# A change to a kernel

A Trainium2 kernel in raw Bass. Each change is traced through the code before it is run; then its result is given, and at the end why.

## The inputs

From the reference program:

~~~python
D_MODEL = 1024
BATCH = 1
SEQ = 256
DEPTH = 1
DEC_BATCH = 8
DEC_SEQ = 16
PAST_LEN = 256
CHUNK = 64
META = 16
HEAD_DIM = 64
MIX_WIDTH = D_MODEL
FOX_WIDTH = MIX_WIDTH // 2
FOX_HEADS = FOX_WIDTH // HEAD_DIM
DIFF_WIDTH = MIX_WIDTH - FOX_WIDTH
DIFF_HEADS = DIFF_WIDTH // (2 * HEAD_DIM)
N_IN = 3 * FOX_WIDTH + FOX_HEADS + 3 * DIFF_WIDTH
SPLITS = [int(i) for i in np.cumsum([FOX_WIDTH, FOX_WIDTH, FOX_WIDTH, FOX_HEADS, DIFF_WIDTH, DIFF_WIDTH, DIFF_WIDTH])[:-1]]
ROPE_THETA = 10000.0
Q_BLOCK = 128
N_EXPERTS = 32
TOP_K = 4
D_FF = D_MODEL
SWIGLU_LIMIT = 7.0
SWIGLU_ALPHA = 1.702
MOE_BLOCK = 128
RMS_EPS = 1e-6
FORGET_BIAS_INIT = 3.0
GAIN_NOISE = 0.01
LAMBDA_STD = 0.1
ROUTER_BIAS_STD = 0.01
BIAS_STD = 0.01
kernel_name = 'fox_diff_hybrid_stream_step'
F32 = jnp.float32
_drawn_inputs = setup_inputs
def setup_inputs(seed: int = 0) -> dict:
    key = jax.random.key(seed)
    ks = iter(jax.random.split(key, 32))
    def normal(shape, scale=1.0):
        return scale * jax.random.normal(next(ks), shape, F32)
    def gain(shape):
        return 1.0 + GAIN_NOISE * normal(shape)
    return {
        'x_prompt': normal((BATCH, SEQ, D_MODEL)),
        'x_sample': normal((DEC_BATCH, DEC_SEQ, D_MODEL)),
        'cache_fox_k': normal((DEPTH, DEC_BATCH, PAST_LEN, FOX_HEADS, HEAD_DIM)),
        'cache_fox_v': normal((DEPTH, DEC_BATCH, PAST_LEN, FOX_HEADS, HEAD_DIM)),
        'cache_fox_logf': jax.nn.log_sigmoid(FORGET_BIAS_INIT + normal((DEPTH, DEC_BATCH, PAST_LEN, FOX_HEADS))),
        'cache_diff_k': normal((DEPTH, DEC_BATCH, PAST_LEN, DIFF_HEADS, 2 * HEAD_DIM)),
        'cache_diff_v': normal((DEPTH, DEC_BATCH, PAST_LEN, DIFF_HEADS, 2 * HEAD_DIM)),
        'meta_tokens': normal((META, D_MODEL)),
        'attn_norm': gain((DEPTH, D_MODEL)),
        'w_in': normal((DEPTH, D_MODEL, N_IN), D_MODEL ** -0.5),
        'b_forget': FORGET_BIAS_INIT + normal((DEPTH, FOX_HEADS), 0.1),
        'fox_q_norm': gain((DEPTH, HEAD_DIM)),
        'fox_k_norm': gain((DEPTH, HEAD_DIM)),
        'diff_q_norm': gain((DEPTH, HEAD_DIM)),
        'diff_k_norm': gain((DEPTH, HEAD_DIM)),
        'lambda_q1': normal((DEPTH, HEAD_DIM), LAMBDA_STD),
        'lambda_k1': normal((DEPTH, HEAD_DIM), LAMBDA_STD),
        'lambda_q2': normal((DEPTH, HEAD_DIM), LAMBDA_STD),
        'lambda_k2': normal((DEPTH, HEAD_DIM), LAMBDA_STD),
        'diff_out_norm': gain((DEPTH, 2 * HEAD_DIM)),
        'w_out': normal((DEPTH, MIX_WIDTH, D_MODEL), MIX_WIDTH ** -0.5),
        'ffn_norm': gain((DEPTH, D_MODEL)),
        'w_router': normal((DEPTH, D_MODEL, N_EXPERTS), D_MODEL ** -0.5),
        'b_router': normal((DEPTH, N_EXPERTS), ROUTER_BIAS_STD),
        'w_gate_up': normal((DEPTH, N_EXPERTS, D_MODEL, 2 * D_FF), D_MODEL ** -0.5),
        'b_gate_up': normal((DEPTH, N_EXPERTS, 2 * D_FF), BIAS_STD),
        'w_down': normal((DEPTH, N_EXPERTS, D_FF, D_MODEL), D_FF ** -0.5),
        'b_down': normal((DEPTH, N_EXPERTS, D_MODEL), BIAS_STD),
    }
def setup_inputs(seed=0):
    import zlib
    import numpy as np
    out = dict(_drawn_inputs(seed))
    spreads = {}
    factors = {'fox_q_norm': 8.0,
     'fox_k_norm': 5.135,
     'diff_k_norm': 3.351,
     'b_gate_up': 8.0,
     'b_down': 8.0}
    for name, (base, spread) in spreads.items():
        noise = np.random.default_rng([zlib.crc32(name.encode()), seed]).standard_normal(out[name].shape)
        drawn = base * np.exp(spread * noise) if base else spread * noise
        out[name] = __import__('jax').numpy.asarray(drawn.astype(out[name].dtype))
    for name, factor in factors.items():
        out[name] = (out[name] * factor).astype(out[name].dtype)
    return out
~~~

## The kernel

This version passes the check below. Parts that the changes do not touch are left out, as marked.

~~~python
import concourse.bass as bass
from concourse import mybir
from contextlib import ExitStack
F32 = mybir.dt.float32
I32 = mybir.dt.int32
U32 = mybir.dt.uint32
ACT = mybir.ActivationFunctionType
ALU = mybir.AluOpType
AX = mybir.AxisListType
D = 1024
META, SEQ, BATCH_D, NEW, PAST = 16, 256, 8, 16, 256
HD = 64
FOX_H, DIFF_H = 8, 4
W = 512
E, TOPK, FF = 32, 4, 1024
P = 128
# ... lines 17 to 24 left out
SLOTS = 64
PAIRS = E // 2
CHUNKS_OVER = 3 * P // SLOTS - 1
PIECES = 24
RING = 16
# ... lines 30 to 42 left out
    before = ((i[:, None] < i[None, :]) * 1.0).astype(np.float32)
    c["ones"] = np.ones((P, P))
    c["iota"] = np.tile(np.arange(64.0), (P, 1))
# ... lines 46 to 67 left out
def build(nc, io, out):
    ctx = ExitStack()
    with ctx:
# ... lines 71 to 73 left out
        banks = [psum[:, 512 * i:512 * (i + 1)] for i in range(8)]
        def sem(name):
            return ctx.enter_context(nc.semaphore(name))
        def at(off, n):
            return arena[:, off:off + n]
        def at3(off, a, b):
            return at(off, a * b).rearrange("p (a b) -> p a b", a=a)
        def slot(s, n=1):
            return at(s * PIECE_W, n * PIECE_W)
        base = RING * PIECE_W
        C = {}
# ... lines 85 to 104 left out
        stat = at(take(48), 48)
# ... lines 106 to 108 left out
        oT = at3(hn0, 8, 3 * P)
# ... lines 110 to 119 left out
        assert a0 + 15328 <= 53200
        t0 = a0 + 11392
        sq = at(t0, 512)
        zn = at(t0 + 512, 512)
        zg = at(t0 + 1024, 512)
        zo = [at(t0 + 1536 + 512 * i, 512) for i in range(2)]
        rb = at(t0 + 2560, 512)
        gains = at3(t0 + 3072, 4, HD)
        lamv = at3(t0 + 3328, 4, HD)
        rot = at(t0 + 3584, 256).rearrange("p (t c h) -> p t c h", t=4, c=2)
        ss8 = at3(t0 + 3840, 2, 8)
# ... lines 131 to 138 left out
        x2n = at3(a0 + 3072, 3, D)
# ... lines 140 to 146 left out
        bdn_rows = rows
        gT = at(a0 + 13312, 384)
        gTb = gT
        sel = [at3(a0 + 13696 + 768 * i, 3, P) for i in range(2)]
        selg = [at3(a0 + 13696 + 768 * i + 384, 3, P) for i in range(2)]
        rt = at(a0 + 13696, 512)
        bgu_rows = at(hn0, 2 * FF)
        RK = at3(lf0, 3, E)
        GT = at3(lf0 + 96, 3, E)
        M = at3(lf0 + 192, 3, E)
        pRK = [at3(hn0 + 2336 + 16 * i, 3, 2) for i in range(2)]
        pG = [at3(hn0 + 2336 + 16 * i + 8, 3, 2) for i in range(2)]
# ... lines 159 to 161 left out
        own_e = [at(hn0 + 2544 + 128 * i, P) for i in range(2)]
        before = at(hn0 + 2800, P)
        ovf = at(hn0 + 2928, 80)
        ovo = at(hn0 + 3008, 80)
        ovm = at(hn0 + 3088, 16)
        junk2 = act
        ident = C["ident"]
# ... lines 169 to 172 left out
        s_x = [sem(f"s_x{t}") for t in range(4)]
        s_win = [sem(f"s_win{b}") for b in range(6)]
        s_wout = sem("s_wout")
        ring_in = [sem(f"ring_in{i}") for i in range(RING)]
        s_ck, s_cv = [sem("s_ck0"), sem("s_ck1")], [sem("s_cv0"), sem("s_cv1")]
        s_v3 = [sem("s_v3_0"), sem("s_v3_1")]
        s_lfc, s_lfn, s_lfout = sem("s_lfc"), sem("s_lfn"), sem("s_lfout")
        s_store = [sem("s_store0"), sem("s_store1")]
# ... lines 181 to 186 stand in the diff
        sq_done, ms_done, rt_done, xn_done = sem("sq_done"), sem("ms_done"), sem("rt_done"), sem("xn_done")
        vec_T, gcol_done, xT_done, hnT_a, hnT_v = sem("vec_T"), sem("gcol_done"), sem("xT_done"), sem("hnT_a"), sem("hnT_v")
        z_done, z_sq, z_ms, z_rt, z_read, z_out, z_copied = [sem(n) for n in
            ("z_done", "z_sq", "z_ms", "z_rt", "z_read", "z_out", "z_copied")]
        z_scaled, z_T, zT_copied, ff_done = sem("z_scaled"), sem("z_T"), sem("zT_copied"), sem("ff_done")
        gain_ready, zero_ready, meta_v = sem("gain_ready"), sem("zero_ready"), sem("meta_v")
        lg_v, lg_a, lf_ready, lam_v, lam_a, comb_ready = [sem(n) for n in
            ("lg_v", "lg_a", "lf_ready", "lam_v", "lam_a", "comb_ready")]
        kc_T, kc_v, kc_a, kc_g = sem("kc_T"), sem("kc_v"), sem("kc_a"), sem("kc_g")
        scored, maxed, exped, normed, turned, turn_copied, mixed, mix_copied = [sem(n) for n in
            ("scored", "maxed", "exped", "normed", "turned", "turn_copied", "mixed", "mix_copied")]
        d_sq, d_sum, d_ms, d_rt, d_done = sem("d_sq"), sem("d_sum"), sem("d_ms"), sem("d_rt"), sem("d_done")
        o_done, y_added, h_sq, h_ms, h_rt, h_n = [sem(n) for n in ("o_done", "y_added", "h_sq", "h_ms", "h_rt", "h_n")]
        h_T, hT_a, hT_v, logit_done, top_done, gate_done, route_done = [sem(n) for n in
            ("h_T", "hT_a", "hT_v", "logit_done", "top_done", "gate_done", "route_done")]
        rank_done, table_done, g_T, gT_copied, bd_done = [sem(n) for n in
            ("rank_done", "table_done", "g_T", "gT_copied", "bd_done")]
        sel_ready, selT_done, selT_copied, xg_done, xg_a, xg_v, piece_done = [sem(n) for n in
            ("sel_ready", "selT_done", "selT_copied", "xg_done", "xg_a", "xg_v", "piece_done")]
# ... lines 206 to 222 stand in the diff
            return banks[7] if units[u][3] == 0 else banks[4 + len(wide_before(u)) % 2]
        def is_n(x):
            return x[1] != "v"
        def is_o(x):
# ... lines 227 to 229 left out
        def free_zo(eng, u, o):
            before = o_before(u, o % 2)
# ... lines 232 to 239 left out
        def last_of(bi):
            return max(i for i, x in enumerate(units) if x[0] == bi) + 1
        def o_before(u, parity):
            return [i for i in range(u) if is_o(units[i]) and upto(is_o, i) % 2 == parity]
        def stores_on(u, parity):
            return sum(1 for i in o_before(u, parity) if is_st(units[i]))
# ... lines 246 to 256 left out
        NA = len(att)
# ... lines 258 to 260 left out
        NT = len(turns)
# ... lines 262 to 303 left out
        def _(sp):
# ... lines 305 to 342 left out
            for u, (bi, kind, g, t) in enumerate(units):
# ... lines 344 to 348 left out
                if kind == "k":
                    sp.wait_ge(z_out, upto(is_n, u + 1))
                    sp.dma_start(dst, zo[upto(is_o, u) % 2][rows_of(u)]).then_inc(s_store[upto(is_o, u) % 2], 16)
                elif kind == "v":
                    sp.wait_ge(z_copied, u + 1 - upto(is_n, u + 1))
                    src = V[:, t - 1, g] if t in (1, 2) else zo[upto(is_o, u) % 2][rows_of(u)]
                    which = s_vout if t in (1, 2) else s_store[upto(is_o, u) % 2]
                    sp.dma_start(dst, src).then_inc(which, 16)
                if u == 0:
# ... lines 358 to 364 stand in the diff
                            sp.dma_start(slot(s).rearrange("p (k n) -> p k n", k=2),
                                         io["w_out"][0, 2 * P * s:2 * P * (s + 1)].rearrange("(k p) n -> p k n", p=P)
                                         ).then_inc(s_wout, 16)
                    else:
                        for n_ in (2 * bi - 4, 2 * bi - 3):
                            sp.dma_start(slot(n_ + LEAD), piece_src(0, n_)).then_inc(ring_in[n_ + LEAD], 16)
            for i in range(2):
                sp.wait_ge(s_store[i], 16 * stores_on(NU, i))
# ... lines 373 to 406 left out
            def refill(it, j):
                q = (j + RING) % (2 * PIECES)
                sp.wait_ge(piece_done, it * (2 * PIECES) + (j + 1))
                pair = it * 2 + (2 if j + RING >= 2 * PIECES else 0) + q // PIECES
# ... lines 411 to 418 left out
            def over(p, r, at_):
                sp.wait_ge(piece_done, at_(PIECES, 0))
                for q in range(PIECES):
                    s, _, use = over_slot(q)
# ... lines 423 to 432 left out
        def _(g_):
            steps = [0]
            def link(ins):
                steps[0] += 1
                ins.then_inc(g_step, 1)
                g_.wait_ge(g_step, steps[0])
# ... lines 439 to 441 left out
            for u, (bi, kind, g, t) in enumerate(units):
# ... lines 443 to 452 left out
                g_.wait_ge(z_scaled, upto(is_n, u + 1))
                free_zo(g_, u, o)
                nc.gpsimd.tensor_tensor(ov, zv, cos, ALU.mult)
                nc.gpsimd.tensor_tensor(bv[:, :, 0], zv[:, :, 1], sin, ALU.mult)
                link(nc.gpsimd.tensor_tensor(bv[:, :, 1], zv[:, :, 0], sin, ALU.mult))
                nc.gpsimd.tensor_tensor(ov[:, :, 0], ov[:, :, 0], bv[:, :, 0], ALU.subtract)
                nc.gpsimd.tensor_tensor(ov[:, :, 1], ov[:, :, 1], bv[:, :, 1], ALU.add).then_inc(z_out, 1)
            g_.wait_ge(zT_copied, upto(is_n, NU))
            for s in range(2 * BATCH_D):
                b, g = s // 2, s % 2
                if s < 2:
                    nc.gpsimd.tensor_copy(kTc[g][:, :, PAST:PAST + META], kT[g][:, :, 0:META])
                else:
                    g_.wait_ge(scored, s_unit[s - 2] + 1)
                nc.gpsimd.tensor_copy(kTc[g][:, :, META + PAST:], kT[g][:, :, NKEY_P + NEW * b:NKEY_P + NEW * (b + 1)]
                                      ).then_inc(kc_g, 1)
                if g == 0:
                    if b == 0:
                        g_.wait_ge(maxed, 2 * FOX_H)
                    else:
                        g_.wait_ge(scored, s_unit[s - 2] + 1)
# ... lines 474 to 476 left out
            def build_sel(u, pair, at_, r=None):
                n0 = [0]
                def lk(ins):
                    n0[0] += 1
                    ins.then_inc(p_step, 1)
# ... lines 482 to 501 stand in the diff
                for u in range(2):
                    g_.wait_ge(piece_done, it * (2 * PIECES) + (u * PIECES + 17))
                    build_sel(u, it * 2 + (u + 2), lambda c, u=u: it * 4 + (4 + 2 * u + c))
            def over(p, r, at_):
                g_.wait_ge(piece_done, at_(PIECES, 0))
                build_sel(0, p, lambda c: at_(4, c - 32), r)
            g_.wait_ge(gate_done, 4)
            over_blocks(g_, over)
        @block.scalar
        def _(ac):
            steps = [0]
            def link(ins):
                steps[0] += 1
                ins.then_inc(a_step, 1)
                ac.wait_ge(a_step, steps[0])
# ... lines 517 to 527 left out
            for t in range(4):
                r0, n = TILES[t]
                ac.wait_ge(xT_done, t + 1)
                for k in range(4):
                    last = nc.scalar.activation(hnT[:, k, r0:r0 + n], banks[2 * t][:, P * k:P * k + n], ACT.Copy,
                                                scale=gcol[:, k:k + 1])
# ... lines 534 to 539 left out
            def zT_evac(u):
                bi, kind, g, t = units[u]
# ... lines 542 to 603 left out
            def turn_evac(i):
# ... lines 605 to 610 left out
                bank = banks[2 + e % 2][:, 0:384].rearrange("p (j r) -> p j r", j=3)
                nf = len(tiles) - 1
                nr = tiles[-1][1]
                nc.scalar.activation(pT[e % 2][:, 0:nf, 0:w], bank[:, 0:nf, 0:w], ACT.Copy)
                nc.scalar.activation(pT[e % 2][0:nr, 2, 0:w], bank[0:nr, 2, 0:w], ACT.Copy).then_inc(turn_copied, 1)
            for i in range(-3, NA + 2):
                if 0 <= i + 3 < NA and att[i + 3]["where"] == "s":
                    kc_evac(att[i + 3]["s"])
                if 0 <= i + 2 < NA:
                    exps(i + 2)
                if 0 <= i < NA and att[i]["turn"]:
                    turn_evac(i)
                if i == s_unit[0] + 1:
                    ac.wait_ge(mix_copied, turn_no[s_unit[0]])
                    for h in range(DIFF_H):
                        nc.scalar.activation(dsq[:, h], oT[:, 4 + h, 0:SEQ], ACT.Square).then_inc(d_sq, 1)
# ... lines 627 to 630 left out
            ac.wait_ge(mix_copied, NT)
            nc.scalar.activation(dsq_s.rearrange("p (h r) -> p h r", h=4), oT[:, 4:8, SEQ:], ACT.Square).then_inc(d_sq, 1)
            ac.wait_ge(d_ms, DIFF_H + 1)
            nc.scalar.activation(dsq_s, dsq_s, ACT.Sqrt).then_inc(d_rt, 1)
            def square(t):
                ac.wait_ge(y_added, 2 * t + 2)
                link(nc.scalar.activation(junk2, y[:, t], ACT.Square, accum_out=stat[:, 20 + t:21 + t]))
                nc.scalar.activation(stat[:, 40:41], stat[:, 20:21], ACT.Copy).then_inc(h_sq, 1)
# ... lines 639 to 644 stand in the diff
                    ac.wait_ge(logit_done, 1)
                for k in range(4):
                    last = nc.scalar.activation(XTr[t][:, k], banks[0][:, P * k:P * (k + 1)], ACT.Copy,
                                                scale=gcol[:, 8 + k:9 + k])
                last.then_inc(hT_a, 1)
            def gates(t):
                ac.wait_ge(top_done, t + 1)
                nc.scalar.activation(rt[:, 64 + 16 * t:68 + 16 * t], rt[:, 16 * t:16 * t + 4], ACT.Exp,
                                     bias=stat[:, 28 + t:29 + t], accum_out=stat[:, 32 + t:33 + t]).then_inc(gate_done, 1)
# ... lines 654 to 665 stand in the diff
            nc.scalar.activation(gTb[0:E], banks[1][0:E, 0:384], ACT.Copy).then_inc(gT_copied, 1)
            def gathered(at_, u):
                ac.wait_ge(xg_done, at_(2, 1))
                for k in range(4):
                    last = nc.scalar.activation(XT[u][:, k], banks[6][:, P * k:P * (k + 1)], ACT.Copy,
                                                scale=gcol[:, 8 + k:9 + k])
                last.then_inc(xg_a, 1)
            def pair(at_, u, next_at=None):
# ... lines 674 to 691 left out
        def _(ve):
            steps = [0]
            def link(ins):
                steps[0] += 1
                ins.then_inc(v_step, 1)
                ve.wait_ge(v_step, steps[0])
# ... lines 698 to 740 left out
            for u, (bi, kind, g, t) in enumerate(units):
# ... lines 742 to 749 left out
                nc.vector.tensor_scalar(ss8[rw, 0], ss8[rw, 0], 1.0 / HD, EPS, ALU.mult, ALU.add).then_inc(z_ms, 1)
                ve.wait_ge(z_rt, m + 1)
                link(nc.vector.reciprocal(ss8[rw, 1], ss8[rw, 1]))
                ins = nc.vector.tensor_tensor(zn[rw].rearrange("p (h d) -> p h d", h=8), z,
                                              ss8[rw, 1].unsqueeze(2).to_broadcast([n, 8, HD]), ALU.mult)
                ins.then_inc(z_read, 1)
                ve.wait_ge(z_read, m + 1)
                gi = 2 * g + (kind == "k")
                if g == 0:
                    o = upto(is_o, u)
                    free_zo(ve, u, o)
                    dst = zo[o % 2]
                else:
                    dst = zg
                    if m and units[[i for i in range(u) if is_n(units[i])][-1]][2] == 1:
                        ve.wait_ge(z_out, m)
                ins = nc.vector.tensor_tensor(dst[rw].rearrange("p (h d) -> p h d", h=8),
                                              zn[rw].rearrange("p (h d) -> p h d", h=8),
                                              gains[rw, gi:gi + 1].to_broadcast([n, 8, HD]), ALU.mult)
                if g == 0:
                    ins.then_inc(z_out, 1)
                    ve.wait_ge(z_out, m + 1)
                    nc.vector.tensor_copy(stat[:, 9:10], stat[:, 8:9]).then_inc(z_scaled, 1)
# ... lines 773 to 817 left out
            def mix_evac(i):
# ... lines 819 to 821 left out
                if x["where"] == "p":
                    cols = slice(P * x["qt"], P * (x["qt"] + 1))
# ... lines 824 to 834 left out
            def o_evac(i):
                x, e = att[i], turn_no[i]
                ve.wait_ge(o_turned, x["s"] + 1)
                cols = slice(SEQ + NEW * x["b"], SEQ + NEW * (x["b"] + 1))
# ... lines 839 to 846 left out
            for i in range(-3, NA + 2):
# ... lines 848 to 865 left out
                if 1 <= h <= DIFF_H:
                    ve.wait_ge(d_rt, h)
                    link(nc.vector.reciprocal(dsq[:, h - 1], dsq[:, h - 1]))
                    nc.vector.scalar_tensor_tensor(out=oT[:, 3 + h, 0:SEQ], in0=oT[:, 3 + h, 0:SEQ],
                                                   scalar=gcol[:, 16:17], in1=dsq[:, h - 1],
                                                   op0=ALU.mult, op1=ALU.mult).then_inc(d_done, 1)
            ve.wait_ge(d_sum, DIFF_H + 1)
            nc.vector.tensor_scalar(dsq_s, banks[3], 1.0 / (2 * HD), EPS, ALU.mult, ALU.add).then_inc(d_ms, 1)
            ve.wait_ge(d_rt, DIFF_H + 1)
            link(nc.vector.reciprocal(dsq_s, dsq_s))
            nc.vector.scalar_tensor_tensor(out=oT[:, 4:8, SEQ:], in0=oT[:, 4:8, SEQ:], scalar=gcol[:, 16:17],
                                           in1=dsq_s.rearrange("p (h r) -> p h r", h=4), op0=ALU.mult, op1=ALU.mult
                                           ).then_inc(d_done, 1)
            ve.wait_ge(s_xr, 48)
            def residual(n):
                t, hf = n // 2, n % 2
                ve.wait_ge(o_done, n + 1)
                cols = slice(512 * hf, 512 * hf + 512)
                nc.vector.tensor_tensor(y[:, t, cols], banks[4 + n % 2], y[:, t, cols], ALU.add).then_inc(y_added, 1)
            def mean(t):
                ve.wait_ge(h_sq, t + 1)
                nc.vector.tensor_scalar(stat[:, 20 + t:21 + t], stat[:, 20 + t:21 + t], 1.0 / D, EPS, ALU.mult, ALU.add
                                        ).then_inc(h_ms, 1)
            def hT_evac(t):
                ve.wait_ge(h_T, t + 1)
                if t == 2:
                    ve.wait_ge(logit_done, 1)
                for k in range(4):
# ... lines 894 to 903 stand in the diff
                ix = rt[:, 16 * t + 8:16 * t + 16]
                ve.wait_ge(logit_done, t + 1)
# ... lines 906 to 908 left out
                nc.vector.tensor_scalar(stat[:, 28 + t:29 + t], m8[:, 0:1], -1.0, None, ALU.mult).then_inc(top_done, 1)
                link(nc.vector.max_index(IDX, m8, L))
                link(nc.vector.tensor_copy(ix, IDX))
                link(nc.vector.tensor_scalar(M[:, t], C["iota"][:, 0:E], ix[:, 0:1], None, ALU.is_equal))
                for j in range(1, TOPK):
                    ins = nc.vector.scalar_tensor_tensor(out=M[:, t], in0=C["iota"][:, 0:E], scalar=ix[:, j:j + 1],
# ... lines 915 to 918 left out
            def gate(t):
# ... lines 920 to 925 left out
                nc.vector.tensor_scalar(GT[:, t], C["iota"][:, 0:E], ix[:, 0:1], g4[:, 0:1], ALU.is_equal, ALU.mult)
                for j in range(1, TOPK):
                    ins = nc.vector.tensor_scalar(tmp[j - 1], C["iota"][:, 0:E], ix[:, j:j + 1], g4[:, j:j + 1],
                                                  ALU.is_equal, ALU.mult)
                link(ins)
                for j in range(1, TOPK):
                    link(nc.vector.tensor_tensor(GT[:, t], GT[:, t], tmp[j - 1], ALU.add))
            for n in range(3):
                residual(n)
# ... lines 935 to 960 stand in the diff
                                             ALU.is_gt))
            link(nc.vector.tensor_tensor_scan(ovo[0:1, 0:80], ovf[0:1], ovf[0:1], 0.0, ALU.add, ALU.bypass))
# ... lines 963 to 966 left out
            def gathered(at_, u):
                ve.wait_ge(xg_done, at_(2, 2))
                for k in range(4):
                    last = nc.vector.tensor_scalar(XT[u][:, 4 + k], banks[7][:, P * k:P * (k + 1)],
                                                   gcol[:, 12 + k:13 + k], None, ALU.mult)
                last.then_inc(xg_v, 1)
            def pair(at_, u, next_at=None):
                K = 8
                n0 = [0]
                def lk(ins):
                    n0[0] += 1
                    ins.then_inc(e_step, 1)
                    ve.wait_ge(e_step, at_(K, n0[0]))
# ... lines 980 to 1003 left out
                for n in range(6):
                    t, hf = n // 2, n % 2
# ... lines 1006 to 1018 stand in the diff
                pair(at_, 0)
            over_blocks(ve, over)
            nc.vector.tensor_copy(stat[:, 9:10], stat[:, 8:9]).then_inc(final, 1)
        @block.tensor
        def _(pe):
            mm = nc.tensor.matmul
            pe.wait_ge(s_const, 16)
            pe.wait_ge(s_vec, 48)
            nc.tensor.transpose(banks[0][:, 480:497], vecs[0:17], ident[0:17, 0:17]).then_inc(vec_T, 1)
# ... lines 1028 to 1041 left out
            def turn_z(u):
                bi, kind, g, t = units[u]
                n = TILES[t][1]
                m = upto(is_n, u)
                pe.wait_ge(z_out, m + 1)
# ... lines 1047 to 1052 left out
                last.then_inc(z_T, 1)
            late = []
# ... lines 1055 to 1063 stand in the diff
                                last.then_inc(z_done, 1)
                elif t != 0:
                    if t == 1:
                        pe.wait_ge(s_win[bi], 16)
                    wide = wide_before(u)
                    if len(wide) >= 2:
                        i = wide[-2]
                        if is_n(units[i]):
                            pe.wait_ge(z_read, upto(is_n, i + 1))
                        else:
                            pe.wait_ge(z_copied, i + 1 - upto(is_n, i + 1))
                    wv = slot(2 * bi, 2).rearrange("p (k n) -> p k n", k=8)
# ... lines 1076 to 1080 left out
                if u == 1:
                    pe.wait_ge(lf_ready, 1)
                    for t_ in range(4):
# ... lines 1084 to 1090 stand in the diff
            pe.wait_ge(zT_copied, upto(is_n, NU))
            pe.wait_ge(lf_ready, 3)
# ... lines 1093 to 1139 left out
            def turn_probs(i):
# ... lines 1141 to 1146 left out
                for c, n, place in key_tiles(x):
                    cols = pr[:, c:c + n]
# ... lines 1149 to 1154 left out
            def mix(i):
                x, e = att[i], turn_no[i]
                pe.wait_ge(turn_copied, e + 1)
                if e >= 2:
                    pe.wait_ge(mix_copied, e - 1)
                O, pt, g = banks[6 + e % 2], pT[e % 2], x["g"]
                tiles = key_tiles(x)
                if x["where"] == "p":
# ... lines 1163 to 1168 stand in the diff
                        v = V[:, place, g, vc] if place < 2 else v3[0][0:META, g, vc]
                        last = mm(dst, v, pt[0:n, place], start=(n_ == 0), stop=(n_ == len(tiles) - 1))
# ... lines 1171 to 1185 left out
            def cum_cached():
                pe.wait_ge(s_lfc, 32)
                pe.wait_ge(s_lfn, 16)
                R = banks[4][0:64]
                mm(R[:, 0:NKEY_S], lf_new[0:META + NEW].rearrange("p b h -> p (b h)"), C["cumul_s"][0:META + NEW, :],
                   start=True, stop=False, skip_group_check=True)
                for t in range(2):
# ... lines 1193 to 1195 left out
                    if t == 0:
                        mm(R[:, P:PAST], w, later.to_broadcast([P, P]), start=False, stop=False, skip_group_check=True)
# ... lines 1198 to 1203 stand in the diff
                if 0 <= i + 3 < NA and att[i + 3]["where"] == "s":
                    turn_cache(att[i + 3]["s"])
# ... lines 1206 to 1213 left out
                h = i - s_unit[0] - 2
                if 0 <= h < DIFF_H:
# ... lines 1216 to 1233 stand in the diff
                    pe.wait_ge(hT_a, t)
                    pe.wait_ge(hT_v, t)
# ... lines 1236 to 1239 left out
            def logits(t):
                pe.wait_ge(hT_a, t + 1)
                pe.wait_ge(hT_v, t + 1)
                pe.wait_ge(s_wrt, 16)
# ... lines 1244 to 1254 stand in the diff
            pe.wait_ge(d_done, DIFF_H + 1)
            project_out(4)
            turn_rows(1)
            project_out(5)
# ... lines 1259 to 1278 stand in the diff
                for k in range(8):
                    for t in range(3):
                        last = mm(banks[6 + k // 4][:, P * (k % 4):P * (k % 4 + 1)], x2n[:, t, P * k:P * (k + 1)],
                                  sel[u][:, t], start=(t == 0), stop=(t == 2))
# ... lines 1283 to 1288 stand in the diff
                pe.wait_ge(xg_a, at_(1, 1))
                pe.wait_ge(xg_v, at_(1, 1))
# ... lines 1291 to 1329 left out
                for n in range(6):
                    t, hf = n // 2, n % 2
# ... lines 1332 to 1339 left out
            def main(it, u, at_, nx):
# ... lines 1341 to 1343 left out
                    pe.wait_ge(ring_in[s], it * (16 * 3) + 16 * (q // RING + 1))
                    return s
# ... lines 1346 to 1359 stand in the diff
                    s, uses, use = over_slot(r)
                    before_ = 16 * PAIRS * PIECES // RING
                    pe.wait_ge(ring_in[s], at_(16 * uses, before_ + 16 * (use + 1) - PAIRS * 16 * uses))
                    return s
                pe.wait_ge(y_added, at_(6, Y_BASE))
# ... lines 1365 to 1377 left out
def kernel(**inputs):
# ... lines 1379 to 1383 left out
    consts, rot, before = constants()
# ... lines 1385 to 1393 left out
~~~

## The check

Each version is built for the chip and then run in the instruction-level simulator with its race detector on. The run must end, and the outputs must be finite and agree with the reference within bounds. A version can fail by a data race, a semaphore race, a deadlock, NaN or inf, wrong values, a read of memory that it has not written, or a refusal by the build. The simulator fills memory that was never written with NaN and refuses most reads of bytes that still belong to an earlier tile.

## Change 1, to the kernel above

~~~diff
--- before.py
+++ after.py
@@ -181,6 +181,7 @@
         s_vout = sem("s_vout")
         s_xr, s_wrt, s_bdn, s_bgu = sem("s_xr"), sem("s_wrt"), sem("s_bdn"), sem("s_bgu")
         s_bef, bs_ready = sem("s_bef"), sem("bs_ready")
+        gates_ready, selg_ready, h_rc = sem("gates_ready"), sem("selg_ready"), sem("h_rc")
         cum_done, ncs_ready, lfT_done = sem("cum_done"), sem("ncs_ready"), sem("lfT_done")
         s_yout = sem("s_yout")
         v_step, a_step, g_step = sem("v_step"), sem("a_step"), sem("g_step")
@@ -206,17 +207,19 @@
         glu_ready, sig_ready, act_ready, scat_done = [sem(n) for n in
             ("glu_ready", "sig_ready", "act_ready", "scat_done")]
         e_step, p_step, final = sem("e_step"), sem("p_step"), sem("final")
-        BLOCKS = [(512, "k", 0), (1024, "v", 0), (2056, "k", 1), (2568, "v", 1), (0, "q", 0), (1544, "q", 1)]
-        units = [(bi, kind, g, t) for bi, (_, kind, g) in enumerate(BLOCKS[:4]) for t in (1, 2, 3)]
+        BLOCKS = [(512, "k", 0), (1024, "v", 0), (2056, "k", 1), (0, "q", 0), (1544, "q", 1), (2568, "v", 1)]
+        META_BLOCKS = [0, 1, 2, 5]
+        units = [(bi, kind, g, t) for bi, (_, kind, g) in enumerate(BLOCKS[:5]) for t in (1, 2, 3)]
         meta0 = len(units)
-        units += [(bi, kind, g, 0) for bi, (_, kind, g) in enumerate(BLOCKS[:4])]
-        units += [(bi + 4, kind, g, t) for bi, (_, kind, g) in enumerate(BLOCKS[4:]) for t in (1, 2, 3)]
+        units += [(bi, *BLOCKS[bi][1:], 0) for bi in META_BLOCKS]
+        units += [(5, *BLOCKS[5][1:], t) for t in (1, 2, 3)]
         NU = len(units)
         def upto(pred, n):
             return sum(1 for x in units[:n] if pred(x))
         def rows_of(u):
             bi, _, _, t = units[u]
-            return slice(32 * bi, 32 * bi + META) if t == 0 else slice(0, P)
+            b = 32 * META_BLOCKS.index(bi) if t == 0 else 0
+            return slice(b, b + META) if t == 0 else slice(0, P)
         def wide_before(u):
             return [i for i in range(u) if units[i][3] != 0]
         def z_bank(u):
@@ -358,7 +361,7 @@
                     sp.wait_ge(xT_done, 4)
                     load_cache(1, "k")
                     load_cache(1, "v")
-                for bi in [b for b in range(6) if last_of(max(b, 3)) == u + 1]:
+                for bi in [b for b in range(6) if last_of(b) == u + 1]:
                     sp.wait_ge(z_done, u + 1)
                     if bi < 2:
                         for s in (2 * bi, 2 * bi + 1):
@@ -482,20 +485,24 @@
                     g_.wait_ge(p_step, at_(n0[0]))
                     nc.gpsimd.tensor_tensor(stat[:, 42:43], stat[:, 43:44], stat[:, 43:44], ALU.add)
                 lk(nc.gpsimd.tensor_copy(pRK[u], RK[:, :, bass.ds(pair * 2, 2)]))
-                lk(nc.gpsimd.tensor_copy(pG[u], GT[:, :, bass.ds(pair * 2, 2)]))
                 if r is not None:
                     lk(nc.gpsimd.tensor_copy(pO, C["offs"][:, bass.ds(r + 1, 1)]))
                     lk(nc.gpsimd.tensor_scalar(pRK[u], pRK[u], pO, None, ALU.subtract))
                 for t in range(3):
                     for x in range(2):
                         cols = slice(SLOTS * x, SLOTS * (x + 1))
-                        nc.gpsimd.tensor_scalar(sel[u][:, t, cols], C["iota"], pRK[u][:, t, x:x + 1], None, ALU.is_equal)
-                        nc.gpsimd.tensor_scalar(selg[u][:, t, cols], C["iota"], pRK[u][:, t, x:x + 1],
+                        last = nc.gpsimd.tensor_scalar(sel[u][:, t, cols], C["iota"], pRK[u][:, t, x:x + 1], None, ALU.is_equal)
+                last.then_inc(sel_ready, 1)
+                nc.gpsimd.tensor_copy(own_e[u][0:E].rearrange("p (x s) -> p x s", x=2),
+                                      ident[0:E, bass.ds(pair * 2, 2)].unsqueeze(2).to_broadcast([E, 2, SLOTS]))
+                lk(nc.gpsimd.tensor_copy(pG[u], GT[:, :, bass.ds(pair * 2, 2)]))
+                for t in range(3):
+                    for x in range(2):
+                        cols = slice(SLOTS * x, SLOTS * (x + 1))
+                        last = nc.gpsimd.tensor_scalar(selg[u][:, t, cols], C["iota"], pRK[u][:, t, x:x + 1],
                                                        pG[u][:, t, x:x + 1], ALU.is_equal, ALU.mult)
-                nc.gpsimd.tensor_copy(own_e[u][0:E].rearrange("p (x s) -> p x s", x=2),
-                                      ident[0:E, bass.ds(pair * 2, 2)].unsqueeze(2).to_broadcast([E, 2, SLOTS])
-                                      ).then_inc(sel_ready, 1)
-            g_.wait_ge(table_done, 3)
+                last.then_inc(selg_ready, 1)
+            g_.wait_ge(table_done, 1)
             for u in range(2):
                 build_sel(u, u, lambda c, u=u: 2 * u + c)
             with g_.Fori(0, PAIRS // 2 - 1) as it:
@@ -639,6 +646,9 @@
             def root(t):
                 ac.wait_ge(h_ms, t + 1)
                 nc.scalar.activation(stat[:, 24 + t:25 + t], stat[:, 20 + t:21 + t], ACT.Sqrt).then_inc(h_rt, 1)
+            def scale(t):
+                ac.wait_ge(h_rc, t + 1)
+                nc.scalar.activation(x2n[:, t], y[:, t], ACT.Copy, scale=stat[:, 24 + t:25 + t]).then_inc(h_n, 1)
             def hT_evac(t):
                 ac.wait_ge(h_T, t + 1)
                 if t == 2:
@@ -654,12 +664,15 @@
             square(0)
             root(0)
             hT_evac(0)
+            scale(0)
             square(1)
             root(1)
             hT_evac(1)
+            scale(1)
             square(2)
             hT_evac(2)
             root(2)
+            scale(2)
             for t in range(3):
                 gates(t)
             ac.wait_ge(g_T, 1)
@@ -894,10 +907,10 @@
                     last = nc.vector.tensor_scalar(XTr[t][:, 4 + k], banks[1][:, P * k:P * (k + 1)],
                                                    gcol[:, 12 + k:13 + k], None, ALU.mult)
                 last.then_inc(hT_v, 1)
-            def scale(t):
+            def invert(t):
                 ve.wait_ge(h_rt, t + 1)
-                link(nc.vector.reciprocal(stat[:, 24 + t:25 + t], stat[:, 24 + t:25 + t]))
-                nc.vector.tensor_scalar(x2n[:, t], y[:, t], stat[:, 24 + t:25 + t], None, ALU.mult).then_inc(h_n, 1)
+                nc.vector.reciprocal(stat[:, 24 + t:25 + t], stat[:, 24 + t:25 + t]).then_inc(h_rc, 1)
+                ve.wait_ge(h_rc, t + 1)
             def route(t):
                 L = rt[:, 128 + 32 * t:160 + 32 * t]
                 m8 = rt[:, 16 * t:16 * t + 8]
@@ -935,26 +948,28 @@
             mean(0)
             hT_evac(0)
             residual(3)
-            scale(0)
+            invert(0)
             mean(1)
             route(0)
             residual(4)
             hT_evac(1)
+            invert(1)
             residual(5)
             hT_evac(2)
-            scale(1)
             mean(2)
             route(1)
-            scale(2)
+            invert(2)
             route(2)
             for t in range(3):
                 gate(t)
+            nc.vector.tensor_copy(stat[:, 9:10], stat[:, 8:9]).then_inc(gates_ready, 1)
             ve.wait_ge(rank_done, 1)
-            for t in range(3):
-                link(nc.vector.scalar_tensor_tensor(out=RK[:, t], in0=banks[3][:, 32 * t:32 * t + 32], scalar=1.0,
-                                                    in1=M[:, t], op0=ALU.add, op1=ALU.mult))
-                nc.vector.tensor_scalar(RK[:, t], RK[:, t], -1.0, None, ALU.add).then_inc(table_done, 1)
-            link(nc.vector.tensor_reduce(ovm[0:1], banks[3][0:1, 96:128].rearrange("p (a b) -> p a b", b=2),
+            nc.vector.scalar_tensor_tensor(out=RK[:, 0], in0=banks[2][:, 0:E], scalar=1.0, in1=M[:, 0],
+                                           op0=ALU.add, op1=ALU.mult)
+            link(nc.vector.scalar_tensor_tensor(out=RK[:, 1:3], in0=banks[3][:, 0:2 * E].rearrange("p (t e) -> p t e", t=2),
+                                                scalar=1.0, in1=M[:, 1:3], op0=ALU.add, op1=ALU.mult))
+            nc.vector.tensor_scalar(RK, RK, -1.0, None, ALU.add).then_inc(table_done, 1)
+            link(nc.vector.tensor_reduce(ovm[0:1], banks[3][0:1, 2 * E:3 * E].rearrange("p (a b) -> p a b", b=2),
                                          AX.X, ALU.max))
             for r in range(CHUNKS_OVER):
                 link(nc.vector.tensor_scalar(ovf[0:1, 16 * r:16 * r + 16], ovm[0:1], float(SLOTS * (r + 1)), None,
@@ -1006,13 +1021,13 @@
                     cols = slice(512 * hf, 512 * hf + 512)
                     ve.wait_ge(scat_done, at_(6, n + 1))
                     nc.vector.tensor_tensor(y[:, t, cols], banks[4 + n % 2], y[:, t, cols], ALU.add).then_inc(y_added, 1)
-            gathered(lambda k, c: c, 0)
             for t in range(3):
                 for hf in range(2):
                     n = 2 * t + hf
                     ve.wait_ge(bd_done, n + 1)
                     cols = slice(512 * hf, 512 * hf + 512)
                     nc.vector.tensor_tensor(y[:, t, cols], banks[4 + n % 2][:, :], y[:, t, cols], ALU.add).then_inc(y_added, 1)
+            gathered(lambda k, c: c, 0)
             run_pairs(ve, lambda it, u, at_, nx: pair(at_, u, nx))
             def over(p, r, at_):
                 gathered(at_, 0)
@@ -1055,9 +1070,10 @@
             for u, (bi, kind, g, t) in enumerate(units):
                 r0, n = TILES[t]
                 if u == meta0:
+                    pe.wait_ge(s_win[5], 16)
                     for k in range(8):
-                        for b in range(4):
-                            wv = slot(2 * b, 2).rearrange("p (k n) -> p k n", k=8)
+                        for b, block_ in enumerate(META_BLOCKS):
+                            wv = slot(2 * block_, 2).rearrange("p (k n) -> p k n", k=8)
                             last = mm(banks[7][32 * b:32 * b + META, :], hnT[:, k, 0:META], wv[:, k],
                                       start=(k == 0), stop=(k == 7))
                             if k == 7:
@@ -1084,7 +1100,8 @@
                         a, b = TILES[t_]
                         last = nc.tensor.transpose(banks[6][0:b, 448 + 8 * t_:456 + 8 * t_], ffl[0:8, a:a + b], ident[0:8, 0:8])
                     last.then_inc(lfT_done, 1)
-                while late and late[0] <= u - 1:
+                newest = u - 1 if u < meta0 else -1 if u < meta0 + 4 else meta0 if u == meta0 + 4 else u
+                while late and late[0] <= newest:
                     turn_z(late.pop(0))
             while late:
                 turn_z(late.pop(0))
@@ -1163,6 +1180,8 @@
                     h = x["h"]
                     if e == 0:
                         pe.wait_ge(meta_v, 4)
+                    if e == 2 * FOX_H:
+                        pe.wait_ge(z_copied, NU - upto(is_n, NU))
                     dst = O[64 * (h % 2):64 * (h % 2) + 64, 0:P] if g == 0 else O[:, 0:P]
                     vc = slice(HD * h, HD * h + HD) if g == 0 else slice(2 * HD * h, 2 * HD * (h + 1))
                     for n_, (c, n, place) in enumerate(tiles):
@@ -1198,6 +1217,15 @@
                     last = mm(R[:, PAST + META:NKEY_S], w, later.to_broadcast([P, NEW]), start=False, stop=(t == 1),
                               skip_group_check=True)
                 last.then_inc(cum_done, 1)
+            def project_out(n):
+                t, hf = n // 2, n % 2
+                if n >= 2:
+                    pe.wait_ge(y_added, n - 1)
+                for k in range(8):
+                    wv = slot(k // 2).rearrange("p (k n) -> p k n", k=2)
+                    last = mm(banks[4 + n % 2], oT[:, k, P * t:P * (t + 1)], wv[:, k % 2, 512 * hf:512 * hf + 512],
+                              start=(k == 0), stop=(k == 7))
+                last.then_inc(o_done, 1)
             for i in range(-3, NA + 2):
                 if i + 5 == s_unit[0]:
                     cum_cached()
@@ -1216,18 +1244,12 @@
                     pe.wait_ge(d_sq, h + 1)
                     pe.wait_ge(kc_v, att[i + 3]["s"] + 1)
                     mm(banks[4][:, 0:SEQ], C["ones"], dsq[:, h], start=True, stop=True).then_inc(d_sum, 1)
-            pe.wait_ge(d_done, DIFF_H)
-            pe.wait_ge(mix_copied, NT)
-            pe.wait_ge(s_wout, 64)
-            def project_out(n):
-                t, hf = n // 2, n % 2
-                if n >= 2:
-                    pe.wait_ge(y_added, n - 1)
-                for k in range(8):
-                    wv = slot(k // 2).rearrange("p (k n) -> p k n", k=2)
-                    last = mm(banks[4 + n % 2], oT[:, k, P * t:P * (t + 1)], wv[:, k % 2, 512 * hf:512 * hf + 512],
-                              start=(k == 0), stop=(k == 7))
-                last.then_inc(o_done, 1)
+                if i == NA - 1:
+                    pe.wait_ge(d_done, DIFF_H)
+                    pe.wait_ge(s_wout, 64)
+                    project_out(0)
+                if i == NA:
+                    project_out(1)
             def turn_rows(t):
                 pe.wait_ge(y_added, 2 * t + 2)
                 if t >= 1:
@@ -1244,11 +1266,10 @@
                 for k in range(8):
                     last = mm(banks[(2, 6, 7)[t]][:, 0:32], XTr[t][:, k], w_rt[:, k], start=(k == 0), stop=(k == 7))
                 last.then_inc(logit_done, 1)
-            project_out(0)
+            project_out(2)
             pe.wait_ge(d_sq, DIFF_H + 1)
+            pe.wait_ge(mix_copied, NT)
             mm(banks[3], C["ones"], dsq_s, start=True, stop=True).then_inc(d_sum, 1)
-            project_out(1)
-            project_out(2)
             turn_rows(0)
             project_out(3)
             logits(0)
@@ -1259,20 +1280,28 @@
             logits(1)
             turn_rows(2)
             logits(2)
+            R = banks[3]
+            pe.wait_ge(s_bef, 16)
+            pe.wait_ge(route_done, 2)
+            mm(banks[2][:, 0:E], before, M[:, 0], start=True, stop=True)
+            mm(R[:, 0:3 * E], C["ones"], M[:, 0:1].to_broadcast([P, 3, E]), start=True, stop=False, skip_group_check=True)
+            mm(R[:, 0:E], before, M[:, 1], start=False, stop=False, skip_group_check=True)
+            mm(R[:, E:3 * E], C["ones"], M[:, 1:2].to_broadcast([P, 2, E]), start=False, stop=False, skip_group_check=True)
             pe.wait_ge(route_done, 3)
-            pe.wait_ge(s_bef, 16)
-            R = banks[3]
-            for t in range(3):
-                for t2 in range(t + 1):
-                    mm(R[:, 32 * t:32 * t + 32], before if t2 == t else C["ones"], M[:, t2],
-                       start=(t2 == 0), stop=(t2 == t))
-            for t in range(3):
-                last = mm(R[:, 96:128], C["ones"], M[:, t], start=(t == 0), stop=(t == 2))
-            last.then_inc(rank_done, 1)
-            pe.wait_ge(table_done, 3)
+            mm(R[:, E:2 * E], before, M[:, 2], start=False, stop=False, skip_group_check=True)
+            mm(R[:, 2 * E:3 * E], C["ones"], M[:, 2], start=False, stop=True, skip_group_check=True).then_inc(rank_done, 1)
+            pe.wait_ge(gates_ready, 1)
             for t in range(3):
                 last = nc.tensor.transpose(banks[1][0:E, P * t:P * (t + 1)], GT[:, t], ident)
             last.then_inc(g_T, 1)
+            pe.wait_ge(gT_copied, 1)
+            pe.wait_ge(s_bdn, 16)
+            for n in range(6):
+                t, hf = n // 2, n % 2
+                if n >= 2:
+                    pe.wait_ge(y_added, 6 + n - 1)
+                mm(banks[4 + n % 2], gTb[0:E, P * t:P * (t + 1)], bdn_rows[0:E, 512 * hf:512 * hf + 512],
+                   start=True, stop=True).then_inc(bd_done, 1)
             pe.wait_ge(s_bgu, 16)
             def gather(at_, u):
                 pe.wait_ge(sel_ready, at_(1, 1))
@@ -1283,6 +1312,7 @@
                     if k % 4 == 3:
                         last.then_inc(xg_done, 1)
             def pair(at_, u, arrived, next_at=None):
+                pe.wait_ge(selg_ready, at_(1, 1))
                 for n in range(4):
                     mm(banks[n], own_e[u][0:E], bgu_rows[0:E, 512 * n:512 * (n + 1)], start=True, stop=False,
                        skip_group_check=True)
@@ -1346,14 +1376,6 @@
                 pair(at_, u, arrived, nx)
             pe.wait_ge(h_n, 3)
             gather(lambda k, c: c, 0)
-            pe.wait_ge(gT_copied, 1)
-            pe.wait_ge(s_bdn, 16)
-            for n in range(6):
-                t, hf = n // 2, n % 2
-                if n >= 2:
-                    pe.wait_ge(y_added, 6 + n - 1)
-                mm(banks[4 + n % 2][:, :], gTb[0:E, P * t:P * (t + 1)], bdn_rows[0:E, 512 * hf:512 * hf + 512],
-                   start=True, stop=True).then_inc(bd_done, 1)
             run_pairs(pe, main)
             def over(p, r_, at_):
                 def arrived(r):
~~~

### Trace

1. The diff, hunk by hunk.
   - Semaphores: `gates_ready`, `selg_ready`, `h_rc` are added.
   - `BLOCKS`/`units` are reordered: 15 wide units, meta units 15 to 18 for blocks 0, 1, 2, 5, then block 5 in units 19 to 21. `rows_of` follows `META_BLOCKS`.
   - SP: the refill test becomes `last_of(b) == u + 1`.
   - GpSimd `build_sel`: `sel` first, then `own_e`, `pG`, `selg`. The start wait drops to `table_done` 1.
   - Scalar: new `scale(t)` writes `x2n`, increments `h_n`.
   - Vector: `scale` becomes `invert`, the order of calls changes, ranks come from banks 2 and 3, and `gathered` moves after the bias adds.
   - PE, meta: a `s_win[5]` wait, weight slots by `META_BLOCKS`, and `newest` for the delayed transposes.
   - PE, attention: a `z_copied` wait at `e == 2 * FOX_H`. `project_out(0)` and `(1)` move into the loop, and `project_out(2)` stands before the bank 3 `d_sum` matmul.
   - PE, tail: new rank matmuls, a `gates_ready` wait, bias matmuls before the gather, a `selg_ready` wait in `pair`.

2. Meta rows and refills. Blocks 0, 1, 2, 5 get rows 0, 32, 64, 96, so `(2568, "v", 1)` stays on row 96 and `(2056, "k", 1)` on 64. `last_of` gives 16, 17, 18, 12, 15, 22 for b = 0 to 5. At u = 15 SP waits for `z_done` 16, which the block 0 meta matmul at k = 7 raises as its last read of slots 0 and 1. No slot is refilled early.

3. Delayed transposes. Does holding back unit 14 lock the two `zo` buffers? At u = 19 PE waits for unit 13's `z_read` (`wide[-2]`), then `newest` is 15 and units 14 and 15 are turned. At u = 20 `wide[-2]` is 14, and unit 17 is turned. At u = 21 it waits for unit 19's `z_copied`: 20 - 14 = 6, and the v units up to there are 3, 4, 5, 16, 18, 19, six. No cycle appears in the printed lines.

4. `z_out` has two producers, Vector for g = 0 and GpSimd for g = 1. Can Vector's increment for unit 9 come before GpSimd's for unit 8? The g = 0 path shows only `free_zo(ve, u, o)`. If `is_o` counts the n units and the v units at t = 0 or 3, unit 8 is o = 6 and unit 9 is o = 7, opposite buffers. Formerly the next g = 0 unit was o = 8 and shared a buffer with unit 8. `turn_z(8)` waits for `z_out` 6. An ordering could still come through Scalar if `zT_evac(8)` precedes the root for unit 9, and those lines are left out. This stays a possible semaphore race, not a certain one.

5. The norm handover. Vector `invert(t)` increments `h_rc` after the reciprocal, and Scalar's `scale(t)` waits for `t + 1`. Stream orders: `invert(0)` needs `root(0)`, which needs `mean(0)`. `mean(1)` needs `square(1)`, behind `scale(0)`, whose `h_rc` 1 is already given, and behind `y_added` 4 from `residual(3)`. The third trip has `invert(2)` after `root(2)`, which follows `mean(2)`. No cycle here.
   The later bias adds overwrite `y` while Scalar could still be reading it. Bias matmuls wait for `gT_copied`, a Scalar instruction behind `scale(2)`. The Trainium skill's PSUM page calls the ScalarE queue strict FIFO, and the Scalar activation that signals comes later in it, so the read is covered.

6. Ranks. Bank 3 receives ones·M0 in three column groups, before·M1 in the first, ones·M1 in the next two, before·M2 in the second, ones·M2 in the third. The groups end as the offsets for tile 1, tile 2 and the total at `2 * E:3 * E`, as the reduce reads. Only the first matmul has `start=True` over columns 0:96. The PSUM page's rule that a first matmul clears bits over the whole bank × quadrants is respected, since bank 3 holds no other open group and tile 0's rank sits in bank 2. `route_done` 2 covers M0 and M1, and 3 covers M2.

7. `build_sel`. `rt` aliases `sel[0]`. `table_done` 1 comes on Vector after every `gate(t)`, so the gates are consumed. `lk` is still called for `pRK` and `pG`, so the counts per call are unchanged. `pair` waits for `selg_ready`, incremented after `own_e` and `selg`. Closed by `last.then_inc(selg_ready, 1)`.

8. `project_out(0)` at `i == NA - 1`. It waits for `d_done` 4 and `s_wout` 64, and reads `oT` columns 0:128, prompt columns only. Scalar's square at `s_unit[0] + 1` waits for the prompt `mix_copied`, and `d_done` follows it. `project_out` 0 and 1 have no `y_added` wait (`n >= 2` is false). Which banks the last sample transposes use is left out.

9. PE after the loop: `project_out(2)`, then `pe.wait_ge(d_sq, DIFF_H + 1)`, `pe.wait_ge(mix_copied, NT)`, then `mm(banks[3], C["ones"], dsq_s, ...).then_inc(d_sum, 1)`. What does `project_out(2)` wait for? With n = 2, `pe.wait_ge(y_added, n - 1)` is `y_added >= 1`.
   Who raises `y_added` first? `residual(0)`, in the Vector stream at `for n in range(3): residual(n)`. The other increments are those of `residual(1)` to `residual(5)`, the bias adds and the scatter adds, all later still.

10. What stands before `residual(0)` on Vector? After its attention loop comes `ve.wait_ge(d_sum, DIFF_H + 1)`, i.e. `d_sum >= 5`, then the `dsq_s` work, `d_done`, `ve.wait_ge(s_xr, 48)`, and only then the definition and calls of `residual`. The diff touches none of these lines. `residual` is defined after the loop, so no left-out line inside it can call it.
    The `d_sum` increments are four in the PE loop (h = 0 to 3), and the fifth is the bank 3 matmul of step 9. So `d_sum` stands at 4.

11. Could the cycle be loosened? PE issues its stream in program order, so the bank 3 matmul cannot pass the sequencer wait in `project_out(2)`. Vector cannot reach `residual(0)` past `d_sum` 5. Before the change, PE did `project_out(0)`, the bank 3 matmul, `project_out(1)` and only then `project_out(2)`, so `d_sum` 5 came first. Now PE holds `y_added` 1 against Vector's `d_sum` 5. Scalar's `ac.wait_ge(d_ms, DIFF_H + 1)` also hangs, since Vector raises that after `d_sum` 5.

12. Weighing. The cycle of steps 9 to 11 is certain on every schedule and rests wholly on printed lines. The `z_out` ordering of step 4 would be met earlier in time but depends on Scalar lines left out, so it ranks second. Forecast: the run reaches the end of attention, PE and Vector wait on each other, and the version does not finish.

Verdict before the run: it deadlocks (chance of passing: 3 in 100).

### Result

The version failed with a semaphore race.

~~~text
SemaphoreRace: DVE (I-2348) increments semaphore 183:z_out from 6 to 7 and is not ordered after SP (I-106)'s wait for it >= 6, which can be met by Pool (I-954) (incremented it to 6) and also by this update: on hardware the wait may pass after either.
~~~

## Trying a fix

Step 4 found it: SP's wait for 6 serves unit 8, Pool supplies increment 6, and DVE's 7 is unit 9's. Vector must wait for `z_out` m before every g = 0 increment; unit 15 after 14 has the same slip. Steps 9 to 11's deadlock is mended too.

~~~diff
--- before.py
+++ after.py
@@ -773,4 +773,6 @@
                     free_zo(ve, u, o)
                     dst = zo[o % 2]
+                    if m:
+                        ve.wait_ge(z_out, m)
                 else:
                     dst = zg
@@ -1267,8 +1269,8 @@
                     last = mm(banks[(2, 6, 7)[t]][:, 0:32], XTr[t][:, k], w_rt[:, k], start=(k == 0), stop=(k == 7))
                 last.then_inc(logit_done, 1)
-            project_out(2)
             pe.wait_ge(d_sq, DIFF_H + 1)
             pe.wait_ge(mix_copied, NT)
             mm(banks[3], C["ones"], dsq_s, start=True, stop=True).then_inc(d_sum, 1)
+            project_out(2)
             turn_rows(0)
             project_out(3)
~~~

Unit 9 now waits for `z_out` 6 and unit 15 for 12, so Vector's increments follow all of Pool's. Pool needs only older transposes, which PE issues before units 9 and 15, so no cycle shows. `d_sum` 5 now precedes the `y_added` 1 wait. The main risk is the banks that the last sample transposes share with the early `project_out(0)` and `project_out(1)`, whose lines are left out. Chance of passing: 70 in 100.

The patched version failed with a data race.

~~~text
RaceCondition: Single-core race (core 0)
WRITE(arena) without proper synchronization with prior op READ(arena) that updates s_store1 to 96, but this WRITE only waited on s_store1 >= 80. The prior op is SDMA packets on HWDGE queue of SP (qSPDynamicHW) engines 0,1,2,3,4,5,6,7,8,9,10,11,12,13,14,15 (#61 on engine 0).
Prior Instruction I-135 :  SP DMACopy wait:S[z_copied]>=8 out=[dt.float32@out_diff_v_s_set:[[512, 128], [1, 512]]] in=[dt.float32@arena_set+51218:[[53200, 128], [1, 512]]] queue=qSPDynamicHW mode=Copy oob_is_err=True cce_op=AluOpType.bypass single_packet=False ant_dge_precooked=True  update:S[s_store1]+=16
[cut]
~~~

### A second try, on top of the first

The first fault is gone and another one that it hid now shows. The message, cut before its writer, names SP's store I-135, waiting for `z_copied` 8: unit 21, o = 17 if `is_o` is as step 4 takes it. Parity 1 stores come from units 1, 5, 7, 15, 17 and 21, hence 96; `free_zo` for unit 21 counts five, 80. Formerly the q units followed every store, and their `free_zo` calls likely covered them. The new `units` order puts block 5's v rows last, so nothing later frees either buffer; only SP waits for all. The writer is likely an attention buffer in the same bytes. The repair must put both full store counts before attention writes: on PE, which feeds the evacuations, on Pool, whose copies need no attention matmul at first, and on Scalar and Vector.

~~~diff
--- before.py
+++ after.py
@@ -462,4 +462,6 @@
                 nc.gpsimd.tensor_tensor(ov[:, :, 1], ov[:, :, 1], bv[:, :, 1], ALU.add).then_inc(z_out, 1)
             g_.wait_ge(zT_copied, upto(is_n, NU))
+            for i in range(2):
+                g_.wait_ge(s_store[i], 16 * stores_on(NU, i))
             for s in range(2 * BATCH_D):
                 b, g = s // 2, s % 2
@@ -621,4 +623,6 @@
                 nc.scalar.activation(pT[e % 2][:, 0:nf, 0:w], bank[:, 0:nf, 0:w], ACT.Copy)
                 nc.scalar.activation(pT[e % 2][0:nr, 2, 0:w], bank[0:nr, 2, 0:w], ACT.Copy).then_inc(turn_copied, 1)
+            for i in range(2):
+                ac.wait_ge(s_store[i], 16 * stores_on(NU, i))
             for i in range(-3, NA + 2):
                 if 0 <= i + 3 < NA and att[i + 3]["where"] == "s":
@@ -848,4 +852,6 @@
                     return
                 ins.then_inc(mix_copied, 1)
+            for i in range(2):
+                ve.wait_ge(s_store[i], 16 * stores_on(NU, i))
             def o_evac(i):
                 x, e = att[i], turn_no[i]
@@ -1109,4 +1115,6 @@
                 turn_z(late.pop(0))
             pe.wait_ge(zT_copied, upto(is_n, NU))
+            for i in range(2):
+                pe.wait_ge(s_store[i], 16 * stores_on(NU, i))
             pe.wait_ge(lf_ready, 3)
             pe.wait_ge(comb_ready, 1)
~~~

All four engines now know the full counts of `s_store` before their attention work, 96 on parity 1. The stores need only `z_copied` and `z_out`, raised earlier in the streams, so no cycle appears. A left-out write that precedes these waits, or another buffer that relied on the q units coming last, could still race. The banks shared by the early `project_out` calls also remain unproved. Chance of passing: 66 in 100.

The patched version passed the check.

Between the last two runs only the store waits were added, so they cured the data race; the move of `project_out(2)` was never run by itself, and the patched version was not run on a chip. The message is cut before its writer, so that an attention buffer was written is inferred. Waits on four engines, guessed at left-out lines, are likely more order than needed; `project_out(2)` loses its early place. Pool also waits for `z_scaled` and in `free_zo`, so it does not need "only older transposes". "every g = 0 increment" is too wide: units 9 and 15 suffice. "follow all of Pool's" is false, since unit 17 raises 14 later. The stores also sit behind SP's `z_done` and `xT_done` waits, not "only" two.

## Why change 1 failed

The deciding rule comes from the message: no unordered increment may meet a threshold meant for another. An increment that the wait did not count is safe once it is ordered after the wait or after the counted ones; Vector's new wait supplies the second. In the passing kernel the next g = 0 unit was o = 8, the buffer of unit 8, so `free_zo` (body partly left out) likely held Vector until that store.

The second run adds a rule: an engine may write a DMA's source bytes again only when it is ordered after that DMA's completion. A count of earlier stores does not cover the last one. Before the change the last stores were those of the meta units, and six q units came after them, whose `free_zo` calls likely counted every store on both parities. Block 5 in last place left nothing behind it. The patched waits count `stores_on(NU, i)`, so they do cover the last store of each buffer.

On the first fault, SP could send `zo[0]` before Pool has finished it, so a chip could be harmed (not run).

The trace in hindsight. Step 4 reached the first fault but closed it as "a possible semaphore race, not a certain one", and step 12 ranked it below the deadlock although it would be "met earlier in time". Step 4 assumed that a hidden Scalar order might save it. A race check asks whether some wait enforces an order, and the message shows that the lines left out hold none. The printed code gives none either: PE runs unit 9's z matmuls before `turn_z(8)`, whose `z_out` 6 wait therefore does not hold unit 9, and `wide[-2]` at u = 9 is unit 7.

No step asked who waits for the last `zo` stores once block 5's v rows close the list. Step 3 looked at the two buffers for a lock only, and the first try's forecast looked at banks instead.

The cycle of steps 9 to 11 stands on printed lines: `project_out(2)` needs `y_added` 1, while `residual(0)` sits behind `d_sum` 5. The first failing run stopped earlier, so step 12's forecast that it reaches the end of attention was false; the second ran with the cycle already mended, so no run showed it. The patched version lacks it, since its bank 3 matmul comes before `project_out(2)`.

To carry over. When units are reordered and two engines raise one semaphore, check at each change of producer that the second engine's increment is ordered after the first's last count, or after the waits that need that count. A buffer wait that used to order them may fall on the other parity. Check too that whoever next writes a buffer's bytes is ordered after the completion of its last store, since the units that used to follow that store may now come before it.
